# A change to a kernel

A Trainium2 kernel in raw Bass. Each change is traced through the code before it is run; then its result is given, and at the end why.

## The inputs

From the reference program:

~~~python
D_MODEL = 2048
BATCH = 1
SEQ = 256
DEPTH = 1
DEC_BATCH = 8
DEC_SEQ = 1
PAST_LEN = 2048
PAGE_SIZE = 128
POOL_WINDOWS = (2, 4, 8, 16)
POOL_GROUPS = 4
POOL_DIM = D_MODEL
POOL_GC = POOL_DIM // POOL_GROUPS
POOL_BUF = 15
D_INNER = 2 * D_MODEL
SSD_HEAD_DIM = 64
SSD_HEADS = D_INNER // SSD_HEAD_DIM
SSD_GROUPS = 8
SSD_HPG = SSD_HEADS // SSD_GROUPS
D_STATE = 128
CONV_WIDTH = 4
CONV_DIM = D_INNER + 2 * SSD_GROUPS * D_STATE
SSD_CHUNK = 128
N_MEM = 256
MEM_HEADS = 4
MEM_HEAD_DIM = 128
MEM_DIM = MEM_HEADS * MEM_HEAD_DIM
D_FF = -(-8 * D_MODEL // (3 * 256)) * 256
IN_DIM = POOL_DIM + D_INNER + CONV_DIM + SSD_HEADS + 2 * D_MODEL
SPLIT_1 = POOL_DIM
SPLIT_2 = SPLIT_1 + D_INNER
SPLIT_3 = SPLIT_2 + CONV_DIM
SPLIT_4 = SPLIT_3 + SSD_HEADS
SPLIT_5 = SPLIT_4 + D_MODEL
ALPHA = (2 * DEPTH) ** 0.25
BETA = (8 * DEPTH) ** -0.25
LN_EPS = 1e-5
RMS_EPS = 1e-5
kernel_name = 'hybrid_pool_ssd_memory_decoder_step'
~~~

The reference program's inputs, by name, type and shape:

~~~text
x_prompt: float32 [1, 256, 2048]
x_sample: float32 [8, 1, 2048]
mem_prompt: float32 [1, 256, 2048]
state_ssd: float32 [1, 8, 64, 64, 128]
state_conv: float32 [1, 8, 3, 6144]
state_pool: float32 [1, 8, 15, 2048]
cache_mem_k: float32 [1, 8, 256, 4, 128]
cache_mem_v: float32 [1, 8, 256, 4, 128]
w_in: float32 [1, 2048, 16448]
w_pool: float32 [1, 4, 512, 512]
pool_scale: float32 [1, 2048]
w_pool_br: float32 [1, 2048, 2048]
conv_w: float32 [1, 4, 6144]
conv_b: float32 [1, 6144]
dt_bias: float32 [1, 64]
a_log: float32 [1, 64]
d_skip: float32 [1, 64]
ssd_norm_w: float32 [1, 4096]
w_ssd_br: float32 [1, 4096, 2048]
w_out: float32 [1, 2048, 2048]
ln_mix_g: float32 [1, 2048]
ln_mix_b: float32 [1, 2048]
w_mq: float32 [1, 2048, 512]
w_mk: float32 [1, 2048, 512]
w_mv: float32 [1, 2048, 512]
w_mo: float32 [1, 512, 2048]
ln_mem_g: float32 [1, 2048]
ln_mem_b: float32 [1, 2048]
w_ffn_gate: float32 [1, 2048, 5632]
w_ffn_up: float32 [1, 2048, 5632]
w_ffn_down: float32 [1, 5632, 2048]
ln_ffn_g: float32 [1, 2048]
ln_ffn_b: float32 [1, 2048]
~~~

## The kernel

This version passes the check below. Parts that the changes do not touch are left out, as marked.

~~~python
from contextlib import ExitStack, contextmanager
import math
import numpy as np
import concourse.bass as bass
from concourse import mybir
F32 = mybir.dt.float32
F32R = mybir.dt.float32r
ALU = mybir.AluOpType
ACT = mybir.ActivationFunctionType
AX_X = mybir.AxisListType.X
P = 128
D_MODEL = 2048
SEQ = 256
NSAMP = 8
T = SEQ + NSAMP
KT = D_MODEL // P
# ... lines 17 to 20 left out
HEADS = 64
# ... lines 22 to 29 left out
N_MEM = 256
MH = 4
MHD = 128
MEM_DIM = MH * MHD
# ... lines 34 to 108 left out
        self.tiles = 2 if kind == "in" else 4
        self.start, self.end = unit, unit + (4 if kind == "in" else 2)
def plan_pooling():
    order = []
    for b in range(8):
        order.append(("in", b))
        if b >= 5 and b % 2:
            order.append(("proj", b // 2 - 2))
    order += [("proj", 2), ("proj", 3)]
    events, block, unit, item = [], 0, 0, 0
    for kind, i in order:
        e = Event(kind, i, block, unit, item)
        block, unit, item = block + len(e.blocks), e.end, item + e.tiles
        events.append(e)
    read = {}
    for n, e in enumerate(events):
        e.ahead = max(e.end + RING, SPLIT_IN_SSD + min(2 * n + 1, 5))
        if e.kind == "proj":
            e.needs = next(p.item + 2 for p in events if p.kind == "in" and p.i == 2 * e.i + 1)
        for m, k in enumerate(e.blocks):
# ... lines 129 to 134 stand in the diff
    ctx = ExitStack()
    with ctx:
        def sem(name):
            return ctx.enter_context(nc.semaphore(name))
        def alloc(stack, name, shape, dt=F32):
            return stack.enter_context(nc.sbuf_tensor("sb_" + name, shape, dt))
        def overlay(skip, **tensors):
            out = []
            with ExitStack() as s:
                if skip:
                    alloc(s, f"skip_{next(iter(tensors))}", [P, skip // 4])
                for name, (shape, *dt) in tensors.items():
                    out.append(alloc(s, name, shape, *dt))
            return out
        raw = alloc(ctx, "raw", [P, RING, UNIT])
        whi = alloc(ctx, "whi", [P, RING, UNIT], F32R)
        wlo = alloc(ctx, "wlo", [P, RING, UNIT], F32R)
        xH = alloc(ctx, "xH", [P, KT, T + 4], F32R)
        xL = alloc(ctx, "xL", [P, KT, T + 4], F32R)
# ... lines 154 to 167 left out
        GP = [ctx.enter_context(nc.psum_tensor(f"G{k}", [P, 2, 512], F32)) for k in range(2)]
        MP = [ctx.enter_context(nc.psum_tensor(f"M{k}", [P, 2, 512], F32)) for k in range(2)]
        G = [[GP[k][:, j, :] for j in range(2)] for k in range(2)]
        M = [MP[j // 2][:, j % 2, :] for j in range(4)]
        SETS = [G[0], G[1], [M[2], M[3]], [M[0], M[1]]]
        PAIRS = [GP[0], GP[1], MP[1], MP[0]]
# ... lines 174 to 177 left out
        def by_sample(x):
            return x[:, SEQ:2 * SEQ].rearrange("p (h g c) -> p h g c", h=MH, c=32)[:, :, :, 0:4]
        YB = 2 * YT * T * 4
# ... lines 181 to 199 left out
        wdt, hist, hpool, S, dAtok, pcol, pxs, ctmp = overlay(
            0, wdt=([P, KT, HEADS],), hist=([P, CT, NSAMP * 3],), hpool=([P, KT, NSAMP, POOL_HIST],),
            S=([HEADS, 8, T],), dAtok=([P, 2, HEADS],), pcol=([HEADS, 4],), pxs=([HEADS, 2 * NSAMP],),
            ctmp=([P, CT, NSAMP],))
# ... lines 204 to 218 left out
        sums, squares, KTm, Vn, mean, lrstd, memH, memL, memraw, PT, sP, smx, snm, srs, sri = overlay(
            0, sums=([P, 2, 2, T],), squares=([P, 2, 2, T],), KTm=([P, MH, N_MEM],), Vn=([P, 2, MEM_DIM],), mean=([P, T],),
            lrstd=([P, T],), memH=([P, KT, N_MEM], F32R), memL=([P, KT, N_MEM], F32R),
            memraw=([P, 2, 4 * N_MEM],), PT=([P, 2, 512],), sP=([P, 2, N_MEM],),
            smx=([P, 10],), snm=([P, 10],), srs=([P, 10],), sri=([P, 10],))
        kc, qT, masked = overlay(YB, kc=([P, MH, NSAMP, N_MEM],), qT=([P, MH, T],), masked=([P, 4, 4, 4, 32],))
        (vc,) = overlay(YB, vc=([P, MH, NSAMP, 2, MHD],))
        oH, oL = overlay(0, oH=([P, MH, T], F32R), oL=([P, MH, T], F32R))
        AT_MEM = (2 * 4 * T + 2 * MH * N_MEM + 2 * T) * 4
        (Pe,) = overlay(AT_MEM + 2 * KT * N_MEM * 4, Pe=([P, 2 * MH, N_MEM],))
# ... lines 229 to 235 left out
        SUMS, SQUARES = [sums, sums2, sums3], [squares, squares2, squares3]
# ... lines 237 to 243 left out
        hi_ready, lo_ready, used = sem("hi_ready"), sem("lo_ready"), sem("used")
        in_x, in_misc, in_hpool = [sem(f"in_x{c}") for c in range(4)], sem("in_misc"), sem("in_hpool")
        act_step, dve_step = sem("act_step"), sem("dve_step")
        s = {n: sem(n) for n in (
# ... lines 248 to 255 left out
            "pt_ps pt_ready o_ps o_hi o_lo zeros qm_ready ss_ps sp_exp spt_ps spt_sb so_ps os_sb ost_ps "
# ... lines 257 to 280 left out
        def _(pe):
# ... lines 282 to 290 left out
            def unit(plan, halfway=None, half_done=None):
# ... lines 292 to 295 left out
                for n, p in enumerate(plan):
                    if halfway and 2 * n == len(plan):
                        halfway()
# ... lines 299 to 302 left out
            def block_units(H, L, kts, out, n=T, between=None, before=None, half_done=None):
                for q in range(0, kts, 4):
                    if before:
                        before(q // 4)
                    order = [(kk, j) for kk in range(4) for j in range(2)]
                    by_tile = half_done if q == kts - 4 else None
                    if by_tile:
                        order = [(kk, j) for j in range(2) for kk in range(4)]
                    unit([(kk * BLK + j * P, H[:, q + kk, 0:n], L[:, q + kk, 0:n], out[j][:, 0:n],
                           q + kk == 0, q + kk == kts - 1) for kk, j in order], half_done=by_tile)
                    if between:
                        between(q // 4)
            def bc_unit(out, j, q, halfway=None):
                unit([(kk * P, xH[:, q + kk, 0:T], xL[:, q + kk, 0:T], out[j][:, 0:T],
                       q + kk == 0, q + kk == KT - 1) for kk in range(8)], halfway)
# ... lines 318 to 321 left out
            def first_bc_units(out):
# ... lines 323 to 325 left out
                for q in (0, 8):
                    pe.wait_ge(s["x_lo"], q // 4 + 1)
                    bc_unit(out, 0, q, halfway=lambda: pe.wait_ge(s["x_lo"], q // 4 + 2))
                    bc_unit(out, 1, q)
            def step_sizes():
                pe.wait_ge(in_misc, N_MISC * 16)
                for k in range(KT):
                    half = M[0][HEADS * (k % 2):HEADS * (k % 2) + HEADS, 0:T]
                    last = pe.matmul(half, wdt[:, k, :], resid[:, k, :], start=k < 2, stop=k >= KT - 2)
# ... lines 335 to 389 left out
            def z_blocks():
                pe.wait_ge(s["raw_ready"], t["raw"].add(2))
                block_units(xH, xL, KT, SETS[0], between=lambda q: token_major() if q == 2 else None)
                pe.wait_ge(s["raw_ready"], t["raw"].add(2))
                block_units(xH, xL, KT, SETS[1], between=lambda q: [head(2 * q), head(2 * q + 1)])
            def bcx_blocks():
                pe.wait_ge(s["z_ready"], t["z"].add(2))
                bc_units(SETS[0])
                state()
                pe.wait_ge(s["z_ready"], t["z"].add(2))
                block_units(xH, xL, KT, SETS[1])
                rms()
                pe.wait_ge(s["fst_ready"], t["fst"].add())
                block_units(xH, xL, KT, SETS[2])
                t["raw"].add(2)
                pe.wait_ge(s["sd_ready"], t["sd"].add())
            first_bc_units(SETS[0])
            step_sizes()
            block_units(xH, xL, KT, SETS[1], between=lambda q: decays(0) if q == 3 else None)
            block_units(xH, xL, KT, SETS[2], between=lambda q: decays(q + 1) if q < 2 else None)
# ... lines 410 to 416 left out
            for e in EVENTS:
                sets = [SETS[k % 4] for k in e.blocks]
# ... lines 419 to 425 left out
                if e.kind == "in":
# ... lines 427 to 433 left out
                    block_units(xH, xL, KT, sets[0])
# ... lines 435 to 438 left out
                else:
                    pe.wait_ge(s["mix_lo"], e.needs)
                    for b in range(2):
                        unit([(kk * BLK + j * P, mixH[:, e.tile + kk, :], mixL[:, e.tile + kk, :], sets[b][j][:, 0:T],
                               kk == 0, kk == 3) for kk in range(4) for j in range(2)])
            def branch(H, L, kts, between=None, ready=None):
                pe.wait_ge(s["sgm"], START["sgm"] + t["sgm"].now())
                block_units(xH, xL, KT, SETS[0], between=between)
                pe.wait_ge(s["br_read"], START["br_read"] + t["br_read"].now())
                pe.wait_ge(s["mix_lo"], 2 * KT)
                if ready:
                    ready()
                block_units(H, L, kts, SETS[1])
# ... lines 452 to 465 left out
            branch(yH, yL, YT, between=sample_squares, ready=y_complete)
# ... lines 467 to 476 left out
            def project(n, H, L, kts, first, ready):
                for b in range(8):
                    if b >= 2:
                        pe.wait_ge(s["res_ready"], 8 * n + b - 1)
                    out = SETS[first + b % 2]
                    def before(q):
                        if b == 0:
                            ready(q)
# ... lines 485 to 488 left out
                    block_units(H, L, kts, out, before=before, half_done=s["half_down"] if n == 2 and b == 7 else None)
            def ln_folded(n):
                for k, name in enumerate(("ln_sum", "ln_sq")):
                    pe.wait_ge(s["dsum_ready"], 2 * n + k + 1)
                    pe.matmul(STAT[n][k][:, 0:T], ones[:, :], SUMS[n][:, k, 0, :], start=True, stop=True).then_inc(s[name], 1)
            def last_sums():
                def add(k, tile, start=False, stop=False):
                    return pe.matmul(STAT[2][k][:, 0:T], ones[:, :], tile, start=start, stop=stop)
                for k in range(2):
                    pe.wait_ge(s["dsum_ready"], 4 + k + 1)
                    add(k, SUMS[2][:, k, 0, :], start=True)
                for j in range(2):
                    pe.wait_ge(s["res_ready"], 24 + j)
                    sums_done = add(0, resid[:, KT - 2 + j, :], stop=j == 1)
                    if j == 1:
                        sums_done.then_inc(s["ln_sum"], 1)
                    pe.wait_ge(s["dsq_ready"], 24 + j)
                    squares_done = add(1, SQUARES[2][:, 1, j, :], stop=j == 1)
                squares_done.then_inc(s["ln_sq"], 1)
            project(0, mixH, mixL, KT, 2, lambda q: pe.wait_ge(s["mix_lo"], 2 * KT + 4 * (q + 1)))
            pe.wait_ge(s["mem_lo"], 4)
            pe.wait_ge(s["sgm"], START["sgm"] + t["sgm"].now())
            pe.wait_ge(s["br_read"], START["br_read"] + t["br_read"].now())
            block_units(memH, memL, KT, SETS[0], n=N_MEM, between=lambda q: ln_folded(0) if q == 1 else None)
            block_units(memH, memL, KT, SETS[2], n=N_MEM)
# ... lines 514 to 520 stand in the diff
                                         kc[:, 2 * p + g // 2, 4 * (g % 2) + j, :], start=j == 0, stop=j == 3)
                last.then_inc(s["ss_ps"], 1)
            def sample_probs():
                pe.wait_ge(s["sp_exp"], 2)
                for p in range(2):
                    for m in range(2):
# ... lines 527 to 533 stand in the diff
                        for g in range(4):
                            last = pe.matmul(X[32 * g:32 * g + 32, p * P:p * P + P], masked[:, 2 * p + m, g, j, :],
                                             vc[:, 2 * p + g // 2, 4 * (g % 2) + j, m, :],
                                             start=m == 0 and j == 0, stop=m == 1 and j == 3)
                last.then_inc(s["so_ps"], 1)
            def sample_back():
                pe.wait_ge(s["os_sb"], 2)
                for p in range(2):
                    last = pe.transpose(X[:, SEQ + p * P:SEQ + p * P + P], sP[:, p, 0:P], ident[:, :])
                last.then_inc(s["ost_ps"], 1)
            def probs(h):
                pe.wait_ge(s["pn_ready"], 2 * h + 2)
                if h == 1:
                    pe.wait_ge(s["vn_ready"], 2)
                if h >= 2:
                    pe.wait_ge(s["pt_ready"], h - 1)
                for m in range(2):
                    for b in range(2):
                        last = pe.transpose(G[1 - h % 2][1][:, (m * 2 + b) * P:(m * 2 + b) * P + P],
                                            Pe[:, 2 * h + b, m * P:m * P + P], ident[:, :])
# ... lines 554 to 561 left out
            def values(b, out, between=None):
                for q in range(4):
                    slot = t["unit"].k % RING
                    pe.wait_ge(lo_ready, t["unit"].add() + RING)
                    for kk in range(4):
                        for m in range(2):
                            k = 4 * q + kk
                            wH, wL = whi[:, slot, kk * BLK:kk * BLK + BLK], wlo[:, slot, kk * BLK:kk * BLK + BLK]
                            mH, mL = memH[:, k, m * P:m * P + P], memL[:, k, m * P:m * P + P]
                            o_ = out[m][:, 0:BLK]
                            pe.matmul(o_, mH, wH, start=k == 0, stop=False)
                            pe.matmul(o_, mH, wL, start=False, stop=False)
                            last = pe.matmul(o_, mL, wH, start=False, stop=k == KT - 1)
                    last.then_inc(used, 1)
                    between(q)
            for b in range(2):
                if b == 1:
                    pe.wait_ge(s["kt_ready"], MH)
                block_units(xH, xL, KT, SETS[3 - b], n=T + 2, before=lambda q: pe.wait_ge(s["gd_lo"], 4 * (q + 1)),
                            between=lambda q: sample_scores(0) if b == 1 and q == 2 else None)
            def scores():
                pe.wait_ge(s["q_ready"], MH)
                for h in range(MH):
                    for b in range(2):
                        last = pe.matmul(M[h][:, b * N_MEM:b * N_MEM + N_MEM], qT[:, h, b * P:b * P + P], KTm[:, h, :],
                                         start=True, stop=True)
                    last.then_inc(s["sc_ps"], 1)
            def among_first_values(q):
                if q == 0:
                    scores()
                elif q == 1:
                    sample_scores(1)
            def among_second_values(q):
                if q == 0:
                    sample_probs()
                probs(q)
                if q in (1, 2):
                    weighted(q - 1)
                if q == 1:
                    sample_out(0)
                    sample_out(1)
                elif q == 3:
                    sample_back()
            values(0, SETS[0], among_first_values)
            pe.wait_ge(s["p_ready"], 4)
# ... lines 607 to 637 stand in the diff
            with rounds(pe, FT // 2 - 3, t, dict(unit=8, sgm=2, h_read=2)):
                pair(0, 1, ready=lambda q: pe.wait_ge(s["x_lo"], 4 + q + 1))
            project(2, hH, hL, FT, 0, lambda q: pe.wait_ge(s["h_lo"], 4 * (q + 1)))
            last_sums()
            assert t["unit"].now() == N_UNITS, (t["unit"].now(), N_UNITS)
        @block.scalar
        def _(act):
            t = Tallies()
            def step(ins):
                ins.then_inc(act_step, 1)
                act.wait_ge(act_step, t["step"].add())
            def split(n):
                u = t["unit"]
                assert u.base % RING == 0 and (u.reg is None or u.per % RING == 0)
                for _ in range(n):
                    slot = u.k % RING
                    lap = u.base // RING + u.k // RING + 1
                    if u.reg is not None:
                        lap = u.reg * (u.per // RING) + lap
                    act.wait_ge(landed[slot], lap * 16)
                    act.wait_ge(used, u.add())
                    act.activation(whi[:, slot, :], raw[:, slot, :], ACT.Copy).then_inc(hi_ready, 1)
            def finished(units):
                act.wait_ge(used, t["done"].add(units) + RING)
            for c in range(4):
                act.wait_ge(in_x[c], 16)
                act.activation(xH[:, 4 * c:4 * c + 4, 0:T], resid[:, 4 * c:4 * c + 4, :],
# ... lines 665 to 679 left out
            def z_block(j):
                finished(4)
                for k in range(2):
                    act.activation(zs[:, 2 * j + k, :], SETS[j][k][:, 0:T], ACT.Silu).then_inc(s["z_ready"], 1)
# ... lines 684 to 688 left out
            def raw_block(i):
                finished(4)
                raws(SETS[i])
            def group(last=False):
# ... lines 693 to 730 left out
                for i in range(XPG):
                    act.wait_ge(s["y3_ready"], t["y3"].add())
                    yt = t["g"].now() * XPG + i
                    dst = yH[:, yt:yt + 1, 0:SEQ] if isinstance(yt, int) else yH[:, bass.ds(yt, 1), 0:SEQ]
                    act.activation(flat(dst), yg[:, i, 0:SEQ], ACT.Copy).then_inc(s["yh_ready"], 1)
# ... lines 736 to 777 left out
            for e in EVENTS:
                n = e.ahead - t["pu"].k
                t["pu"].add(n)
                if e.kind == "in":
# ... lines 782 to 785 left out
                    for j in range(2):
                        act.activation(U[:, e.i % 2, j, POOL_HIST:UT], SETS[e.blocks[0] % 4][j][:, 0:T], ACT.Copy)\
# ... lines 788 to 811 left out
            def gate(splits=4):
# ... lines 813 to 815 left out
                for j in range(2):
                    act.activation(sgA[:, j, :], SETS[0][j][:, 0:T], ACT.Sigmoid).then_inc(s["sgm"], 1)
# ... lines 818 to 827 left out
            with rounds(act, 8, t, dict(unit=8, done=8, br=2)):
                gate()
# ... lines 830 to 838 left out
            gate(splits=2)
            merge()
            with rounds(act, 7, t, dict(unit=12, done=12, br=2, mf=2)):
                gate()
# ... lines 843 to 846 left out
            def ln_squares(n, b):
# ... lines 848 to 853 left out
                dst = SUMS[n][:, 1] if b == 0 else SQUARES[n][:, b % 2]
                act.activation(dst, resid[:, 2 * b:2 * b + 2, :], ACT.Square).then_inc(s["dsq_ready"], 1)
# ... lines 856 to 870 left out
            def ln_high(n, c):
                act.wait_ge(s["xn_ready"], 8 * n + 2 * c + 2)
                act.activation(xH[:, 4 * c:4 * c + 4, 0:T], resid[:, 4 * c:4 * c + 4, :], ACT.Copy)\
                   .then_inc(s["x_hi"], 1)
            def gain_columns_high(n):
                for k, name in enumerate((f"ln_{LN[n]}_g", f"ln_{LN[n]}_b")):
                    act.activation(xH[:, :, T + k:T + k + 1], vcol(name, 0, KT).rearrange("p (k o) -> p k o", o=1), ACT.Copy)\
                       .then_inc(s["gb_hi"], 1)
            def gain_high(n, b):
                for k in (2 * b, 2 * b + 1):
                    act.activation(xH[:, k, 0:T], resid[:, k, :], ACT.Copy, scale=vcol(f"ln_{LN[n]}_g", k))\
# ... lines 882 to 898 left out
            def keys(b):
                finished(4)
                for j in range(2):
                    act.activation(KTm[:, 2 * b + j, :], SETS[2 * b][j][:, 0:N_MEM], ACT.Copy).then_inc(s["kt_ready"], 1)
            def values(b):
                finished(4)
                for m in range(2):
                    act.activation(Vn[:, m, b * BLK:b * BLK + BLK], SETS[3 * b][m][:, 0:BLK], ACT.Copy)\
                       .then_inc(s["vn_ready"], 1)
            def query_columns(b):
                finished(4)
                act.activation(cols[:, b], PAIRS[3 - b][:, :, T:T + 2], ACT.Copy).then_inc(s["cols_ready"], 1)
# ... lines 911 to 919 left out
                   .then_inc(s["qm_ready"], 1)
            ln_squares(0, 7)
            gain_high(0, 7)
            split(1)
            ln_mean(0)
            split(1)
            ln_sd(0)
            split(2)
            keys(0)
            split(2)
            ln_affine(0, 0)
            split(1)
            ln_affine(0, 1)
            split(1)
            ln_affine(0, 2)
            keys(1)
            split(1)
            ln_affine(0, 3)
            split(3)
# ... lines 939 to 948 stand in the diff
                    n = 2 * h + b
                    act.activation(Pe[:, n, :], M[h][:, b * N_MEM:b * N_MEM + N_MEM], ACT.Exp, bias=snm[:, n:n + 1],
                                   scale=MHD ** -0.5, accum_out=srs[:, n:n + 1]).then_inc(s["p_ready"], 1)
            for h in range(MH):
                exps(h)
            split(2)
            act.wait_ge(s["smx_ready"], 1)
            for p in range(2):
                act.activation(sP[:, p, :], G[1][0][:, p * N_MEM:p * N_MEM + N_MEM], ACT.Exp, bias=snm[:, 8 + p:9 + p],
                               scale=MHD ** -0.5, accum_out=srs[:, 8 + p:9 + p]).then_inc(s["sp_exp"], 1)
            split(1)
            values(0)
            def transposed(h):
                act.wait_ge(s["pt_ps"], h + 1)
                if h >= 2:
                    act.wait_ge(s["o_ps"], h - 1)
                act.activation(PT[:, h % 2, :], G[1 - h % 2][1][:, :], ACT.Copy).then_inc(s["pt_ready"], 1)
            def output_high(h):
                act.wait_ge(s["o_ps"], h + 1)
                act.activation(oH[:, h, 0:SEQ], attended(h), ACT.Copy).then_inc(s["o_hi"], 1)
            split(1)
            transposed(0)
            split(1)
            transposed(1)
# ... lines 973 to 982 stand in the diff
            output_high(2)
            output_high(3)
            sqrt_table()
            gain_columns_high(1)
            act.wait_ge(s["kv_out"], 32)
            for b in range(8):
                split(1)
                if b == 1:
                    ln_pivot(1)
                if b:
                    ln_squares(1, b - 1)
                    gain_high(1, b - 1)
            ln_squares(1, 7)
            gain_high(1, 7)
            t["done"].add(8)
            def columns(k, pair):
                finished(4)
                act.activation(cols[:, k], PAIRS[pair][:, :, T:T + 2], ACT.Copy).then_inc(s["cols_ready"], 1)
            def silu_fixed(p):
                for j in range(2):
                    act.wait_ge(s["fixed"], 4 + 4 * p + j + 1)
                    act.activation(sgF[:, j, :], sgF[:, j, :], ACT.Silu, bias=cols[:, 0, j, 1:2]).then_inc(s["sgm"], 1)
            def hidden_high():
                i = t["h"].now()
# ... lines 1007 to 1019 stand in the diff
            hidden_high()
            split(2)
            ln_affine(1, 1)
            split(2)
            ln_affine(1, 2)
            columns(0, 1)
            split(1)
            silu_fixed(1)
            split(3)
            ln_affine(1, 3)
            columns(1, 2)
            hidden_high()
            split(4)
            columns(0, 0)
            silu_fixed(2)
            for c in range(4):
                split(1)
                act.wait_ge(used, t["done"].now() + c + 1 + RING)
                ln_high(1, c)
# ... lines 1039 to 1048 left out
            for n, with_states in ((16, True), (FT // 2 - 19, False)):
                extra = dict(std=4, b_in0=1, b_in1=1) if with_states else {}
                with rounds(act, n, t, dict(unit=8, done=8, h=2, **extra)) as r:
# ... lines 1052 to 1056 left out
                    for j in range(2):
                        act.activation(sgF[:, j, :], SETS[0][j][:, 0:T], ACT.Silu).then_inc(s["sgm"], 1)
# ... lines 1059 to 1087 left out
        def _(dve):
# ... lines 1089 to 1097 left out
            def split(n):
                u = t["unit"]
                for _ in range(n):
                    slot = u.k % RING
                    dve.wait_ge(hi_ready, u.add())
                    dve.tensor_tensor(wlo[:, slot, :], raw[:, slot, :], whi[:, slot, :].bitcast(F32), ALU.subtract)\
                       .then_inc(lo_ready, 1)
# ... lines 1105 to 1113 left out
            for c in range(4):
                dve.wait_ge(s["x_hi"], c + 1)
                dve.tensor_tensor(xL[:, 4 * c:4 * c + 4, 0:T], resid[:, 4 * c:4 * c + 4, :],
                                  xH[:, 4 * c:4 * c + 4, 0:T].bitcast(F32), ALU.subtract).then_inc(s["x_lo"], 1)
# ... lines 1118 to 1149 left out
            for k in range(CONV_W - 1):
                dst = chist if k == 0 else ctmp
                step(dve.tensor_tensor(dst[:, :, :], hv[:, :, :, k], cw[:, :, k:k + 1].to_broadcast([P, CT, NSAMP]), ALU.mult))
# ... lines 1153 to 1377 left out
            for e in EVENTS:
# ... lines 1379 to 1392 left out
                else:
                    dve.wait_ge(used, t["done"].now() + RING)
                    for j in range(4):
                        dve.tensor_scalar(tmp[:, (e.item + j) % 4, :], SETS[e.blocks[j // 2] % 4][j % 2][:, 0:T],
                                          vcol("pool_scale", e.tile + j), None, ALU.mult).then_inc(s["wp_ready"], 1)
                    low(e)
            def readout(u, slot):
# ... lines 1400 to 1407 left out
                dst = CS[:, row:row + 1, :] if isinstance(row, int) else CS[:, bass.ds(row, 1), :]
                dve.wait_ge(s["ss_used"], t["row"].add())
                mark(dve.tensor_reduce(flat(dst), prod[:, :, :], AX_X, ALU.add))
            def gated():
# ... lines 1412 to 1414 left out
                for j in range(2):
                    dve.tensor_tensor(flat(resid[:, bass.ds(i + j, 1), :]), SETS[1][j][:, 0:T], sgA[:, j, :], ALU.mult)\
# ... lines 1417 to 1447 left out
            def merge():
# ... lines 1449 to 1451 left out
                for j in range(2):
                    r = flat(resid[:, bass.ds(i + j, 1), :])
                    step(dve.tensor_tensor(tmp[:, j, :], SETS[1][j][:, 0:T], sgA[:, j, :], ALU.mult))
# ... lines 1455 to 1469 left out
            def residual(n, b, pair, parts=False):
                two = resid[:, 2 * b:2 * b + 2, :]
                if parts:
                    step(dve.scalar_tensor_tensor(out=two, in0=xH[:, 2 * b:2 * b + 2, 0:T].bitcast(F32), scalar=ALPHA,
                                                  in1=pair[:, :, 0:T], op0=ALU.mult, op1=ALU.add))
                    dve.scalar_tensor_tensor(out=two, in0=xL[:, 2 * b:2 * b + 2, 0:T].bitcast(F32), scalar=ALPHA, in1=two,
                                             op0=ALU.mult, op1=ALU.add).then_inc(s["res_ready"], 1)
                else:
                    dve.scalar_tensor_tensor(out=two, in0=two, scalar=ALPHA, in1=pair[:, :, 0:T],
                                             op0=ALU.mult, op1=ALU.add).then_inc(s["res_ready"], 1)
# ... lines 1480 to 1487 left out
            def add_tiles(n, b):
                dve.wait_ge(s["res_ready"], 8 * n + b + 1)
                acc = SUMS[n][:, 0]
                if b == 1:
                    dve.wait_ge(s["first_ready"], n + 1)
                else:
                    after(t["sum_at"].k)
                t["sum_at"].k = mark(dve.tensor_tensor(acc, resid[:, 0:2, :] if b == 1 else acc,
                                                       resid[:, 2 * b:2 * b + 2, :], ALU.add))
# ... lines 1497 to 1507 left out
            def gain_columns_low(n):
                for k, name in enumerate((f"ln_{LN[n]}_g", f"ln_{LN[n]}_b")):
                    dve.wait_ge(s["gb_hi"], 2 * n + k + 1)
                    dve.tensor_tensor(xL[:, :, T + k:T + k + 1], vcol(name, 0, KT).rearrange("p (k o) -> p k o", o=1),
                                      xH[:, :, T + k:T + k + 1].bitcast(F32), ALU.subtract)
            def gain_low(n, b):
                for k in (2 * b, 2 * b + 1):
                    dve.wait_ge(s["gd_hi"], KT * n + k + 1)
                    dve.scalar_tensor_tensor(out=xL[:, k, 0:T], in0=resid[:, k, :], scalar=vcol(f"ln_{LN[n]}_g", k),
                                             in1=xH[:, k, 0:T].bitcast(F32), op0=ALU.mult, op1=ALU.subtract)\
                       .then_inc(s["gd_lo"], 1)
            gain_columns_low(0)
            for b in range(8):
# ... lines 1521 to 1529 left out
                residual(0, b, PAIRS[2 + b % 2], parts=True)
                if b:
                    add_tiles(0, b)
# ... lines 1533 to 1556 left out
            def ln_low(n, c):
                dve.wait_ge(s["x_hi"], 4 * n + c + 1)
                dve.tensor_tensor(xL[:, 4 * c:4 * c + 4, 0:T], chunk(c),
                                  xH[:, 4 * c:4 * c + 4, 0:T].bitcast(F32), ALU.subtract).then_inc(s["x_lo"], 1)
            def fix(n, k, pair, out):
                dve.wait_ge(s["cols_ready"], t["cols"].add())
                finished(4)
                step(dve.tensor_tensor(out[:, :, :], PAIRS[pair][:, :, 0:T], both(RSTD[n]), ALU.mult))
                for j in range(2):
                    dve.scalar_tensor_tensor(out=out[:, j, :], in0=MEAN[n][:, :], scalar=cols[:, k, j, 0:1], in1=out[:, j, :],
                                             op0=ALU.mult, op1=ALU.add).then_inc(s["fixed"], 1)
                t["fixed"].add(2)
            split(2)
            ln_variance(0)
            split(1)
            ln_rstd(0)
            dve.memset(flat(masked[:, :, :, :, :].rearrange("p a g j c -> p (a g) (j c)")), 0.0).then_inc(s["zeros"], 1)
            split(1)
            for c in range(4):
                ln_scale(0, c)
                split(1)
# ... lines 1578 to 1586 stand in the diff
                dve.tensor_scalar(snm[:, 2 * h:2 * h + 2], smx[:, 2 * h:2 * h + 2], -MHD ** -0.5, None, ALU.mult)\
                   .then_inc(s["mx_ready"], 1)
            def normalised(h):
                for n in (2 * h, 2 * h + 1):
                    dve.wait_ge(s["p_ready"], n + 1)
                step(dve.reciprocal(sri[:, 2 * h:2 * h + 2], srs[:, 2 * h:2 * h + 2]))
                for n in (2 * h, 2 * h + 1):
                    dve.tensor_scalar(Pe[:, n, :], Pe[:, n, :], sri[:, n:n + 1], None, ALU.mult).then_inc(s["pn_ready"], 1)
            normalised(0)
            normalised(1)
            split(1)
            normalised(2)
            normalised(3)
            split(1)
            dve.wait_ge(s["ss_ps"], 2)
            step(dve.tensor_reduce(smx[:, 8:10], G[1][0][:, :].rearrange("p (k m) -> p k m", k=2), AX_X, ALU.max))
            dve.tensor_scalar(snm[:, 8:10], smx[:, 8:10], -MHD ** -0.5, None, ALU.mult).then_inc(s["smx_ready"], 1)
            split(2)
            dve.wait_ge(s["sp_exp"], 2)
            step(dve.reciprocal(sri[:, 8:10], srs[:, 8:10]))
# ... lines 1607 to 1609 left out
                                       G[1][0][:, k * P:k * P + P].rearrange("p (g c) -> p g c", c=32)[:, :, 0:4])
            last.then_inc(s["spt_sb"], 1)
            split(2)
            dve.wait_ge(s["so_ps"], 2)
            for p in range(2):
                dve.tensor_scalar(sP[:, p, 0:P], G[1][0][:, p * P:p * P + P], sri[:, 8 + p:9 + p], None, ALU.mult)\
                   .then_inc(s["os_sb"], 1)
            split(2)
            t["done"].add(8)
            def output_low(h, n):
                dve.wait_ge(s["o_hi"], n)
                dve.tensor_tensor(oL[:, h, 0:SEQ], attended(h), oH[:, h, 0:SEQ].bitcast(F32), ALU.subtract)\
                   .then_inc(s["o_lo"], 1)
            output_low(0, 1)
            output_low(1, 2)
            dve.wait_ge(s["o_hi"], 3)
            dve.tensor_tensor(oL[:, :, SEQ:T].rearrange("p h (g j) -> p h g j", j=4), by_sample(G[1][0]),
                              oH[:, :, SEQ:T].rearrange("p h (g j) -> p h g j", j=4).bitcast(F32), ALU.subtract)\
               .then_inc(s["o_lo"], 1)
            output_low(2, 4)
# ... lines 1630 to 1644 stand in the diff
                if b:
# ... lines 1646 to 1652 stand in the diff
            def up_fixed(pair):
                dve.wait_ge(s["h_hi"], START["h_hi"] + t["h"].now())
                fix(1, 1, pair, hf)
                dve.wait_ge(s["sgm"], START["sgm"] + t["sg"].add(2))
                dve.wait_ge(s["fixed"], t["fixed"].now())
                for j in range(2):
                    dve.scalar_tensor_tensor(out=hf[:, j, :], in0=hf[:, j, :], scalar=cols[:, 1, j, 1:2], in1=sgF[:, j, :],
                                             op0=ALU.add, op1=ALU.mult).then_inc(s["h_read"], 1)
            def hidden_low():
                i = t["h"].now()
                for j in range(2):
# ... lines 1664 to 1677 stand in the diff
            ln_scale(1, 1)
            split(2)
            ln_scale(1, 2)
            split(1)
            fix(1, 0, 1, sgF)
            split(1)
            ln_scale(1, 3)
            split(3)
            up_fixed(2)
            hidden_low()
            split(4)
            fix(1, 0, 0, sgF)
            for c in range(4):
                split(1)
                if c == 3:
                    up_fixed(1)
                ln_low(1, c)
            hidden_low()
            def states(r, c):
                dve.wait_ge(s[f"st_in{c}"], t[f"s_in{c}"].add() * 16)
# ... lines 1698 to 1704 left out
            for n, with_states in ((16, True), (FT // 2 - 19, False)):
                extra = dict(out=4, s_in0=1, s_in1=1) if with_states else {}
                with rounds(dve, n, t, dict(unit=8, done=8, sg=2, h=2, **extra)) as r:
# ... lines 1708 to 1717 left out
                    for j in range(2):
                        dve.tensor_tensor(hf[:, j, :], SETS[1][j][:, 0:T], sgF[:, j, :], ALU.mult).then_inc(s["h_read"], 1)
# ... lines 1720 to 1725 left out
            for b in range(7):
# ... lines 1727 to 1730 left out
                residual(2, b, PAIRS[b % 2])
                if b:
                    add_tiles(2, b)
# ... lines 1734 to 1772 left out
        def _(pool):
# ... lines 1774 to 1779 left out
            for dst, src in misc:
                pool.dma_start(dst, src).then_inc(in_misc, 16)
# ... lines 1782 to 1806 left out
            for half in range(2):
                src = scr_dts.rearrange("(t h) k -> h t k", h=2)[half:half + 1]
                pool.dma_start(dts[64 * half:64 * half + 64, :, :], src.to_broadcast([64, YT, 2 * NSAMP]))\
# ... lines 1810 to 1825 left out
            pool.wait_ge(s["outs"], 48)
            for u in range(4):
                load_sample(u, u // 2, u, u)
            with rounds(pool, GROUPS - 2, t, {}) as g:
                for u in range(4, NSAMP + 4):
                    alone(s["ss_used"], g * NSAMP + (u - 3))
                    load_sample(g * NSAMP + u, g * 4 + u // 2, u % NSAMP, u % 4)
            done, last = (GROUPS - 2) * NSAMP, (GROUPS - 1) * NSAMP
            for u in range(4, NSAMP):
                pool.wait_ge(s["ss_used"], done + u - 3)
                load_sample(done + u, (GROUPS - 2) * 4 + u // 2, u, u % 4)
            for u in range(NSAMP):
                pool.wait_ge(s["ss_used"], last + max(u - 2, u % 3 - 3))
                load_sample(last + u, (GROUPS - 1) * 4 + u // 2, u, u % 3)
            pool.wait_ge(s["mix_lo"], 3 * KT)
            for c in range(4):
                if c >= 2:
                    pool.wait_ge(s["mem_lo"], c - 1)
                pool.dma_start(memraw[:, c % 2, :], a["memT"][:, c * 4 * N_MEM:(c + 1) * 4 * N_MEM])\
# ... lines 1845 to 1858 stand in the diff
            pool.dma_start(o["mem_v"], flat(Vn[:, :, :])).then_inc(s["kv_out"], 16)
            pool.wait_ge(s["x_lo"], 8)
            def load_pair(r, c):
                pool.dma_start(st[:, c].rearrange("p b i n -> p (b i n)"),
                               a["state_ssd"][bass.ds(r * 2 + c, 1)].rearrange("g p c -> (g p) c"))\
                    .then_inc(s[f"st_in{c}"], 16)
                pool.dma_start(bcb[:, c, :], scr_bc[bass.ds(r * 4 + 2 * c, 2), :].rearrange(
                    "(o b) n -> o (b n)", o=1).to_broadcast([P, 2 * P])).then_inc(s[f"b_in{c}"], 16)
            def store_pair(r, c):
                pool.dma_start(o["new_ssd_s"][bass.ds(r * 2 + c, 1)].rearrange("g p c -> (g p) c"),
                               st[:, c].rearrange("p b i n -> p (b i n)")).then_inc(s[f"st_out{c}"], 16)
            for c in range(2):
                load_pair(0, c)
            with rounds(pool, 15, t, {}) as r:
                for c in range(2):
                    alone(s["st_done"], r * 4 + (2 * c + 2 + START["st_done"]))
                    store_pair(r, c)
                    alone(s[f"st_out{c}"], r * 16 + 16)
                    load_pair(r + 1, c)
# ... lines 1878 to 1908 left out
def kernel(**inputs):
# ... lines 1910 to 1945 left out
    arrays = {
# ... lines 1947 to 1949 left out
        "memT": feature_major(x["mem_prompt"][0]).reshape(P, KT * N_MEM),
# ... lines 1951 to 1960 left out
        "kc": x["cache_mem_k"][0].transpose(3, 2, 0, 1).reshape(P, -1),
        "vc": x["cache_mem_v"][0].reshape(NSAMP, 2, P, MH, MHD).transpose(2, 3, 0, 1, 4).reshape(P, -1),
# ... lines 1963 to 1965 left out
    outs = {
        "yT": (P, KT * T), "new_ssd_p": (GROUPS, P, XPG * P), "tails": (P, CT * 11), "utail": (P, KT * 23),
        "mem_k": (P, MH * N_MEM), "mem_v": (P, 2 * MEM_DIM), "new_ssd_s": (GROUPS * 4, P, UNIT),
# ... lines 1969 to 1985 left out
    mem_k = r["mem_k"].reshape(P, MH, N_MEM).transpose(2, 1, 0)[None, None]
    mem_v = r["mem_v"].reshape(P, 2, MEM_DIM).transpose(1, 0, 2).reshape(1, 1, N_MEM, MH, MHD)
    return (y[None, :SEQ], y[SEQ:, None], new_ssd_p, tail[None, None, :3], utail[None, None, :15], mem_k, mem_v,
            new_ssd_s, new_conv_s, new_pool_s)
~~~

## The check

Each version is built for the chip and then run in the instruction-level simulator with its race detector on. The run must end, and the outputs must be finite and agree with the reference within bounds. A version can fail by a data race, a semaphore race, a deadlock, NaN or inf, wrong values, a read of memory that it has not written, or a refusal by the build. The simulator fills memory that was never written with NaN and refuses most reads of bytes that still belong to an earlier tile.

## Change 1, to the kernel above

~~~diff
--- before.py
+++ after.py
@@ -129,6 +129,8 @@
             read[k] = (e.kind, e.i * e.tiles + 2 * m + 2)
     return events, read
 EVENTS, READ = plan_pooling()
+OUT_SETS = (1, 0, 2)
+OUT_PAIRS = (1, 0, 2)
 def flat(ap):
     return ap.rearrange("p a b -> p (a b)")
 def build(nc, a, o):
@@ -514,7 +516,7 @@
             X = G[1][0]
             def sample_scores(p):
                 pe.wait_ge(s["qm_ready"], p + 1)
-                pe.wait_ge(s[f"kc_in{p}"], 16)
+                pe.wait_ge(s[f"kc_in{p}"], 4 * 16)
                 for j in range(4):
                     for g in range(4):
                         last = pe.matmul(X[32 * g:32 * g + 32, p * N_MEM:p * N_MEM + N_MEM], masked[:, p, g, j, :],
@@ -527,7 +529,7 @@
                         last = pe.transpose(X[:, (2 * p + m) * P:(2 * p + m) * P + P], sP[:, p, m * P:m * P + P], ident[:, :])
                 last.then_inc(s["spt_ps"], 1)
             def sample_out(p):
-                pe.wait_ge(s[f"vc_in{p}"], 16)
+                pe.wait_ge(s[f"vc_in{p}"], 4 * 16)
                 pe.wait_ge(s["spt_sb"], 1)
                 for m in range(2):
                     for j in range(4):
@@ -607,31 +609,31 @@
             values(1, SETS[3], among_second_values)
             weighted(2)
             weighted(3)
-            pe.wait_ge(s["o_hi"], MH + 1)
-            pe.wait_ge(s["o_lo"], MH + 1)
+            pe.wait_ge(s["o_lo"], 3)
             for b in range(8):
                 if b >= 3:
                     pe.wait_ge(s["res_ready"], 8 + b - 2)
-                out = SETS[b % 3]
+                out = SETS[OUT_SETS[b % 3]]
                 if b == 2:
                     pivot_sum(1)
                 unit([(kk * BLK + j * P, oH[:, kk, :], oL[:, kk, :], out[j][:, 0:T],
-                       kk == 0, b == 0 and kk == 3) for kk in range(4) for j in range(2)])
+                       kk == 0, b == 0 and kk == 3) for kk in range(4) for j in range(2)],
+                     halfway=lambda: pe.wait_ge(s["o_lo"], MH + 1) if b == 0 else None)
                 if b == 2:
-                    for k in (1, 2):
+                    for k in OUT_SETS[1:]:
                         less_pivot(1, SETS[k], stop=True).then_inc(s["pv_used"], 1)
                 elif b > 2:
                     less_pivot(1, out, stop=True).then_inc(s["pv_used"], 1)
             def pair(gate, up, ready=None, between=None, n=T):
                 pe.wait_ge(s["sgm"], START["sgm"] + t["sgm"].now())
-                block_units(xH, xL, KT, SETS[gate], n=n, before=ready, between=between)
+                block_units(xH, xL, KT, SETS[gate], n=n, before=ready)
                 pe.wait_ge(s["h_read"], START["h_read"] + t["h_read"].now())
-                block_units(xH, xL, KT, SETS[up], n=n)
+                block_units(xH, xL, KT, SETS[up], n=n, between=between)
                 t["sgm"].add(2)
                 t["h_read"].add(2)
             pe.wait_ge(s["res_ready"], 8 + 6)
             pair(2, 0, n=T + 2, ready=lambda q: pe.wait_ge(s["gd_lo"], KT + 4 * (q + 1)),
-                 between=lambda q: ln_folded(1) if q == 3 else None)
+                 between=lambda q: ln_folded(1) if q == 0 else None)
             pair(1, 2, n=T + 2)
             pe.wait_ge(s["h_read"], START["h_read"] + 2)
             pair(0, 1, n=T + 2)
@@ -939,10 +941,10 @@
             query_columns(0)
             split(1)
             queries(0)
-            split(3)
+            split(2)
             query_columns(1)
-            split(1)
             queries(1)
+            split(2)
             def exps(h):
                 act.wait_ge(s["mx_ready"], h + 1)
                 for b in range(2):
@@ -973,10 +975,10 @@
             split(1)
             transposed(2)
             output_high(0)
-            split(1)
+            values(1)
             transposed(3)
             output_high(1)
-            values(1)
+            split(1)
             act.wait_ge(s["ost_ps"], 1)
             act.activation(oH[:, :, SEQ:T].rearrange("p h (g j) -> p h g j", j=4), by_sample(G[1][0]), ACT.Copy)\
                .then_inc(s["o_hi"], 1)
@@ -1007,13 +1009,12 @@
                 for j in range(2):
                     act.wait_ge(s["h_read"], START["h_read"] + t["h"].add())
                     act.activation(flat(hH[:, bass.ds(i + j, 1), :]), hf[:, j, :], ACT.Copy).then_inc(s["h_hi"], 1)
-            split(4)
+            split(5)
             ln_mean(1)
             ln_sd(1)
             columns(0, 2)
             split(1)
             silu_fixed(0)
-            split(1)
             ln_affine(1, 0)
             split(2)
             columns(1, 0)
@@ -1578,9 +1579,9 @@
             split(4)
             t["done"].add(8)
             fix(0, 0, 3, qT[:, 0:2, :])
-            split(4)
+            split(3)
             fix(0, 1, 2, qT[:, 2:4, :])
-            split(1)
+            split(2)
             for h in range(MH):
                 dve.wait_ge(s["sc_ps"], h + 1)
                 step(dve.tensor_reduce(smx[:, 2 * h:2 * h + 2], M[h][:, :].rearrange("p (b m) -> p b m", b=2), AX_X, ALU.max))
@@ -1630,15 +1631,18 @@
             output_low(3, 5)
             gain_columns_low(1)
             for b in range(8):
-                split(1)
+                if b:
+                    split(1)
                 if b == 1:
                     first_less_pivot(1)
                 finished(1)
                 if b:
                     dve.wait_ge(s["pv_used"], b)
                 dve.wait_ge(s["xn_ready"], b + 1)
-                residual(1, b, PAIRS[b % 3])
-                if 0 < b < 7:
+                residual(1, b, PAIRS[OUT_PAIRS[b % 3]])
+                if b == 0:
+                    split(1)
+                if 0 < b < 5:
                     add_tiles(1, b)
                 if 2 <= b < 7:
                     add_squares(1, b - 1)
@@ -1646,7 +1650,8 @@
                     gain_low(1, b - 1)
             gain_low(1, 7)
             split(1)
-            add_tiles(1, 7)
+            for b in (5, 6, 7):
+                add_tiles(1, b)
             add_squares(1, 6)
             add_squares(1, 7)
             fold(1)
@@ -1664,14 +1669,14 @@
                     dve.wait_ge(s["h_hi"], START["h_hi"] + t["h"].add())
                     m = lambda x: flat(x[:, bass.ds(i + j, 1), :])
                     dve.tensor_tensor(m(hL), hf[:, j, :], m(hH).bitcast(F32), ALU.subtract).then_inc(s["h_lo"], 1)
-            split(2)
+            split(3)
             ln_variance(1)
             split(1)
             ln_rstd(1)
             fix(1, 0, 2, sgF)
             split(1)
             ln_scale(1, 0)
-            split(3)
+            split(2)
             up_fixed(0)
             hidden_low()
             split(1)
@@ -1845,14 +1850,20 @@
                     .then_inc(s[f"mem_in{c % 2}"], 16)
             pool.wait_ge(s["res_ready"], 8)
             pool.wait_ge(s["outs"], 48)
-            HALF = 2 * NSAMP * N_MEM
+            QUARTER = 2 * NSAMP * N_MEM // 4
             for half in range(2):
-                pool.dma_start(kc[:, 2 * half:2 * half + 2].rearrange("p h b m -> p (h b m)"),
-                               a["kc"][:, half * HALF:(half + 1) * HALF]).then_inc(s[f"kc_in{half}"], 16)
+                for q in range(4):
+                    dst = kc[:, 2 * half:2 * half + 2].rearrange("p h b m -> p (h b m)")
+                    pool.dma_start(dst[:, q * QUARTER:(q + 1) * QUARTER],
+                                   a["kc"][:, (4 * half + q) * QUARTER:(4 * half + q + 1) * QUARTER])\
+                        .then_inc(s[f"kc_in{half}"], 16)
             for half in range(2):
                 pool.wait_ge(s["ss_ps"], half + 1)
-                pool.dma_start(vc[:, 2 * half:2 * half + 2].rearrange("p h b m d -> p (h b m d)"),
-                               a["vc"][:, half * HALF:(half + 1) * HALF]).then_inc(s[f"vc_in{half}"], 16)
+                for q in range(4):
+                    dst = vc[:, 2 * half:2 * half + 2].rearrange("p h b m d -> p (h b m d)")
+                    pool.dma_start(dst[:, q * QUARTER:(q + 1) * QUARTER],
+                                   a["vc"][:, (4 * half + q) * QUARTER:(4 * half + q + 1) * QUARTER])\
+                        .then_inc(s[f"vc_in{half}"], 16)
             pool.wait_ge(s["kt_ready"], MH)
             pool.dma_start(o["mem_k"], flat(KTm[:, :, :])).then_inc(s["kv_out"], 16)
             pool.wait_ge(s["vn_ready"], 4)
~~~

### Trace

1. Hunks in order.
- `OUT_SETS` and `OUT_PAIRS` = (1, 0, 2) are new.
- `kc_in`/`vc_in` thresholds rise from 16 to 64, and the pool loads are cut in four.
- PE output projection: initial wait is `o_lo` 3, with 5 taken halfway through b == 0. Banks are permuted.
- `pair`: `between` moves to the up block, so `ln_folded(1)` runs after its first unit.
- ACT: one split moves behind `queries(1)`, `values(1)` moves ahead of `transposed(3)`, and `split(4)`…`split(1)` becomes `split(5)`.
- DVE: splits move around `fix(0, 1, 2, …)`, around the residual of b == 0 and around `ln_variance(1)`. `add_tiles` for 5 and 6 joins 7 after the loop.

2. Quartered loads. `QUARTER` = 2·8·256/4 = 1024, and a half of `kc` is 2·8·256 = 4096 = 4·1024. For half 1, q 3 the source runs 7168..8192, the end of the array. `vc` has 2·8·2·128 = 4096 per half, so the same slices fit. Can 64 be reached with a quarter missing? Four DMAs of 16 give exactly 64, so only all four complete it. The Trainium skill's DMA page warns that intermediate values of a shared semaphore say nothing about which data landed; no printed wait uses one. `vc` overlays `kc` at `YB` with equal size, and `pool.wait_ge(s["ss_ps"], half + 1)` still precedes all four quarters of each half.

3. `o_lo` 3. DVE increments are for heads 0 and 1, then the sample columns of all heads (after `o_hi` 3), then heads 2 and 3. The plan has 8 entries with kk outermost, and `2 * n == len(plan)` fires at n = 4, which is kk = 2. Entries 0 to 3 read `oH`/`oL` heads 0 and 1 only, all T columns: heads by increments 1 and 2, samples by 3. Heads 2 and 3 are read after 5. ACT still issues `o_hi` in the order 0, 1, samples, 2, 3. The lambda runs inside its own iteration, so b is right.

4. PSUM for the early start. b = 0 now writes `SETS[1]` = G[1][0], G[1][1]. G[1][0] is X; its last readers are the ACT sample copy and the DVE subtract behind `o_lo` 3. G[1][1] held transposes of h = 0 and 2, read by `transposed(2)`. ACT issues the latter before the sample copy, and `o_lo` 3 implies `o_hi` 3. Might `attended(2)` or `attended(3)` lie in G[1]? The definition is left out. X is occupied with sample data when `weighted(0)` runs, and G[1][1] takes all 512 columns of transposes; for heads 2 and 3 the printed uses do not settle it, but G[0][0] or M is likely, and those are not written by b = 0.

5. Bank rotation. Sets by b: 1, 0, 2, 1, 0, 2, 1, 0. DVE reads `PAIRS[OUT_PAIRS[b % 3]]`, which is the same bank. b = 3 waits for `res_ready` 9, i.e. residual 0, the last reader of set 1. After b == 2, `less_pivot` goes to sets 0 and 2 in that order. DVE b = 1 needs `pv_used` 1 and reads set 0; b = 2 needs 2 and reads set 2. These match. The bank of `pivot_sum(1)` is left out.

6. Is `SETS[0]` free for the FFN up block? It now carries b = 7, while PE waits only for `res_ready` 14. However, the gate's `before` at q = 3 waits `gd_lo` 32, which `gain_low(1, 7)` gives after residual 7 on DVE. Gate set 2 was last used by b = 5, covered by 14.

7. Split tallies, relative to the start of the memory phase. `e.ahead` is at least `e.end + RING`, so splitting runs a ring ahead after pooling; the gates between are partly left out. ACT: 12 at `query_columns(0)`, 15 at `query_columns(1)` (done 16), 17 afterwards as before. DVE: 12 at the first `fix`, 15 at the second, 17 afterwards. Unit 16 is then already split so long as the lead is above one. DVE's printed counts run one above ACT's at each shared point (25 against 24 before the output loop), so its lead is one less. A few slots of ring suffice.

8. Does `values(1)` before `transposed(3)` close a cycle? It waits for unit 24. PE reaches it via `probs(2)` (`pt_ready` 1) and `weighted(1)`, whose needs are `transposed(0)` and `transposed(1)`, already issued. `probs(3)` follows the last `used` increment. `transposed(3)` then needs `pt_ps` 4 and `o_ps` 2, both from PE. `sample_back` needs `os_sb` 2, which DVE gives before its next `split(2)`. That split's second trip needs ACT's 24th, issued after `output_high(1)` and depending on nothing later in DVE. No cycle appears. Vn columns of b = 1 are separate from those that `weighted(0)` and `weighted(1)` read.

9. Output loop, b = 0. DVE takes `finished(1)` before its 26th split; unit 25 is already split at lead RING-1. ACT's 25th split needs unit 25 used and feeds that 26th. At b = 1, ACT's split precedes `ln_pivot(1)`, so DVE's 27th is fed before the pivot exchange.

10. FFN start. ACT's `split(5)` brings 37, whose slot frees with unit 37, the first up unit. PE waits there on `h_read` at its START value, already met. Then `ln_folded(1)` waits for `dsum_ready`, from DVE's `fold(1)`, which needs only the split counted 34. DVE's 37 and 38 need ACT's 36 and 37, both before `ln_mean(1)`. DVE's 39 needs ACT's 38, issued after `columns(0, 2)` and before `silu_fixed(0)`. DVE's 40 and 41 need ACT's 39 and 40, after `ln_affine(1, 0)`, which follows `ln_scale(1, 0)` on DVE's side. Totals return to the old 40 and 41.

11. Deferred `add_tiles`. Tiles 5, 6 and 7 are added once each; each waits `res_ready` and `after(t["sum_at"].k)`, so the accumulator chain is semaphore-ordered. `resid` is not rewritten until `ln_scale(1, 0)`, after `fold(1)`. The squares order is unchanged. `STAT[1]`'s bank is left out; on the printed lines its readers stay ahead of the `sgm` increments that gate the following pair.

12. Weighing: every printed dependence is kept. The riskiest new access is PE writing G[1] at `o_lo` 3, closed by `pe.wait_ge(s["o_lo"], 3)` together with ACT's order. What remains is the unseen placement of `attended`, the pivot and `STAT`, and the ring lead. The forecast is a pass.

Verdict before the run: it passes the check (chance of passing: 85 in 100).

### Result

The version passed the check. It also gave the right result on a Trainium2 chip.

## Why change 1 passed

A near version failed with a data race:

~~~text
PsumBankConflict: PSUM bank conflict (core 0): PE WRITE(G0) and the earlier Activation READ(G0) both use PSUM bank 0, partitions 0-31, and nothing orders them: the earlier instruction is Activation instruction #903 and engine PE is only synchronized with Activation instructions through #902.
Prior Instruction I-9427 : ACT Activation wait:S[o_ps]>=3 out=[dt.float32r@sb_oH_set+528:[[1056, 128], [1, 256]]] in=[dt.float32@G0_set:[[1024, 128], [1, 256]], 0, 1, 0] func=ActivationFunctionType.Copy  update:S[o_hi]++1
[cut]
~~~

From that version to this one:

~~~diff
--- before.py
+++ after.py
@@ -130,4 +130,6 @@
     return events, read
 EVENTS, READ = plan_pooling()
+OUT_SETS = (1, 0, 2)
+OUT_PAIRS = (1, 0, 2)
 def flat(ap):
     return ap.rearrange("p a b -> p (a b)")
@@ -612,5 +614,5 @@
                 if b >= 3:
                     pe.wait_ge(s["res_ready"], 8 + b - 2)
-                out = SETS[b % 3]
+                out = SETS[OUT_SETS[b % 3]]
                 if b == 2:
                     pivot_sum(1)
@@ -619,5 +621,5 @@
                      halfway=lambda: pe.wait_ge(s["o_lo"], MH + 1) if b == 0 else None)
                 if b == 2:
-                    for k in (1, 2):
+                    for k in OUT_SETS[1:]:
                         less_pivot(1, SETS[k], stop=True).then_inc(s["pv_used"], 1)
                 elif b > 2:
@@ -1638,5 +1640,5 @@
                     dve.wait_ge(s["pv_used"], b)
                 dve.wait_ge(s["xn_ready"], b + 1)
-                residual(1, b, PAIRS[b % 3])
+                residual(1, b, PAIRS[OUT_PAIRS[b % 3]])
                 if b == 0:
                     split(1)
~~~

The easiest place to break was the first output-projection unit, which PE now starts at `pe.wait_ge(s["o_lo"], 3)`. That count covers heads 0 and 1 and the sample copy, but not `output_high(2)`.

The near version wrote b == 0 to `SETS[b % 3]`, that is `SETS[0]`. Its message names PE writing G0 against an ACT read of G0, bank 0. The read waits `S[o_ps]>=3` and writes `sb_oH_set+528`; 528 = 2·264, so it is `output_high(2)`. PE was synchronized only through #902, and the read is #903.

`OUT_SETS = (1, 0, 2)` puts b == 0 in G[1]. G[1][0] is last read by the sample copy and its DVE subtract, which gives the third `o_lo`. G[1][1] is last read by `transposed(2)`, earlier in ACT's strict FIFO. G[0] is written at b == 1, after `halfway=lambda: pe.wait_ge(s["o_lo"], MH + 1) if b == 0 else None` has taken 5. `OUT_PAIRS` and `OUT_SETS[1:]` keep the DVE reads and the pivot corrections on the same banks.

The rule, from the message and the PSUM skill page, is that two engines touching one bank and quadrant need an order between them. The old kernel had it from waiting for `MH + 1` on both `o_hi` and `o_lo` first.

The trace in hindsight. The forecast was right. Step 4 decided it, with the operand halves of step 3: G[1] is drained at `o_lo` 3, and G[0] waits for 5. Its placement of `attended` was inferred from left-out lines; the message confirms G[0][0] for head 2.

Step 1 miscounts where it says "one split moves behind `queries(1)`": ACT had taken 17 splits before `queries(1)` and now takes 15, so two move behind it, as step 7's own counts show.

Step 7 is false in "DVE's printed counts run one above ACT's at each shared point": by its own recount both are 12 at the first query block, 15 at the second and 17 afterwards. The difference of one appears only later, 25 against 24. The ring lead there, used in steps 8 to 10, is a guess from left-out lines.

The simulator pass settles the doubts on `attended`, the pivot bank, `STAT[1]` and the lead as far as the check goes; the chip run gave a right result.

To carry over. When a wait before a PSUM write is lowered to let work start early, list the last reader of every bank the first writes touch and check that the lowered count covers it; operands being ready does not make the output bank free.
